# Regrouping the sample-state outer-product updates into four four-bank units and rescheduling them among the late gate projections and the triangular-inverse merge chain

A Trainium2 kernel in raw Bass, reviewed for correctness before it was run.

## The reference

~~~python
import jax, jax.numpy as jnp
from jax import lax
import numpy as np
D_MODEL = 1024
BATCH = 1
SEQ = 256
DEPTH = 1
DEC_BATCH = 8
DEC_SEQ = 4
PAST_LEN = 2048
PAGE_SIZE = 128
POOL_WINDOWS = (2, 4, 8, 16)
POOL_GROUPS = len(POOL_WINDOWS)
POOL_GROUP_DIM = 128
POOL_DIM = POOL_GROUPS * POOL_GROUP_DIM
POOL_BUF = max(POOL_WINDOWS) - 1
N_HEADS = 8
HEAD_DK = 128
HEAD_DV = 128
QK_DIM = N_HEADS * HEAD_DK
V_DIM = N_HEADS * HEAD_DV
CONV_WIDTH = 4
CONV_DIM = 2 * QK_DIM + V_DIM
DELTA_CHUNK = 64
N_GROUPS = 4
EXPERTS_PER_GROUP = 8
N_EXPERTS = N_GROUPS * EXPERTS_PER_GROUP
TOP_K = 2
D_EXPERT = 256
IN_DIM = POOL_DIM + CONV_DIM + 2 * N_HEADS + V_DIM + 2 * D_MODEL
SPLITS = [int(s) for s in np.cumsum([POOL_DIM, CONV_DIM, N_HEADS, N_HEADS, V_DIM, D_MODEL])]
EPS = 1e-6
kernel_name = 'hybrid_pool_gdn_hmoe_step'
def rmsnorm(x, w):
    xf = x.astype(jnp.float32)
    y = xf * lax.rsqrt(jnp.mean(xf * xf, axis=-1, keepdims=True) + EPS)
    return (y * w.astype(jnp.float32)).astype(x.dtype)
def l2norm(x):
    xf = x.astype(jnp.float32)
    return xf * lax.rsqrt(jnp.sum(xf * xf, axis=-1, keepdims=True) + EPS)
def pool_mix(u, buf, pos0, w_pool, pool_scale):
    B, T, _ = u.shape
    ext = jnp.concatenate([buf.astype(u.dtype), u], axis=1)
    cs = jnp.cumsum(ext.astype(jnp.float32), axis=1)
    cs = jnp.pad(cs, ((0, 0), (1, 0), (0, 0)))
    pos = pos0 + jnp.arange(T)
    means = []
    for gi, win in enumerate(POOL_WINDOWS):
        sl = slice(gi * POOL_GROUP_DIM, (gi + 1) * POOL_GROUP_DIM)
        s = cs[:, POOL_BUF + 1:POOL_BUF + 1 + T, sl] - cs[:, POOL_BUF + 1 - win:POOL_BUF + 1 - win + T, sl]
        cnt = jnp.minimum(win, pos + 1).astype(jnp.float32)
        means.append(s / cnt[None, :, None])
    pooled = jnp.stack(means, axis=2) - u.astype(jnp.float32).reshape(B, T, POOL_GROUPS, POOL_GROUP_DIM)
    y = jnp.einsum('btgc,gcd->btgd', pooled.astype(u.dtype), w_pool)
    y = y * pool_scale.reshape(POOL_GROUPS, POOL_GROUP_DIM)
    return y.reshape(B, T, POOL_DIM), ext[:, -POOL_BUF:]
def causal_conv(u, buf, w_conv):
    T = u.shape[1]
    ext = jnp.concatenate([buf.astype(u.dtype), u], axis=1)
    out = ext[:, 0:T] * w_conv[0]
    for j in range(1, CONV_WIDTH):
        out = out + ext[:, j:j + T] * w_conv[j]
    return jax.nn.silu(out), ext[:, -(CONV_WIDTH - 1):]
def gated_delta_chunked(q, k, v, g, beta, s0, chunk):
    B, T, H, DK = q.shape
    DV = v.shape[-1]
    n = T // chunk
    f32 = jnp.float32
    def blocks(a):
        a = a.astype(f32).reshape((B, n, chunk) + a.shape[2:])
        return jnp.moveaxis(a, 2, 3)
    q = blocks(q) * DK ** -0.5
    k = blocks(k)
    v = blocks(v)
    g = blocks(g)
    beta = blocks(beta)
    G = jnp.cumsum(g, axis=-1)
    idx = jnp.arange(chunk)
    causal = idx[:, None] >= idx[None, :]
    strict = idx[:, None] > idx[None, :]
    decay = jnp.exp(jnp.where(causal, G[..., :, None] - G[..., None, :], -jnp.inf))
    kb = k * beta[..., None]
    A = jnp.einsum('bnhid,bnhjd->bnhij', kb, k) * decay * strict
    eye = jnp.eye(chunk, dtype=f32)
    t_inv = lax.linalg.triangular_solve(eye + A, jnp.broadcast_to(eye, A.shape),
                                        left_side=True, lower=True, unit_diagonal=True)
    w = jnp.einsum('bnhij,bnhjd->bnhid', t_inv, kb * jnp.exp(G)[..., None])
    u = jnp.einsum('bnhij,bnhjd->bnhid', t_inv, v * beta[..., None])
    q_dec = q * jnp.exp(G)[..., None]
    a_qk = jnp.einsum('bnhid,bnhjd->bnhij', q, k) * decay
    g_last = G[..., -1]
    k_dec = k * jnp.exp(g_last[..., None] - G)[..., None]
    def step(S, xs):
        w_c, u_c, qd_c, aqk_c, kd_c, gl_c = xs
        v_new = u_c - jnp.einsum('bhcd,bhde->bhce', w_c, S)
        o_c = jnp.einsum('bhcd,bhde->bhce', qd_c, S) + jnp.einsum('bhij,bhje->bhie', aqk_c, v_new)
        S = S * jnp.exp(gl_c)[..., None, None] + jnp.einsum('bhcd,bhce->bhde', kd_c, v_new)
        return S, o_c
    xs = (jnp.moveaxis(w, 1, 0), jnp.moveaxis(u, 1, 0), jnp.moveaxis(q_dec, 1, 0),
          jnp.moveaxis(a_qk, 1, 0), jnp.moveaxis(k_dec, 1, 0), jnp.moveaxis(g_last, 1, 0))
    S, o = lax.scan(step, s0.astype(f32), xs)
    o = jnp.moveaxis(jnp.moveaxis(o, 0, 1), 3, 2).reshape(B, T, H, DV)
    return o, S
def hier_moe(h, w_router_group, b_router_group, w_router_expert, b_router_expert, w_gate, w_up, w_down):
    hf = h.astype(jnp.float32)
    lg = hf @ w_router_group.astype(jnp.float32) + b_router_group.astype(jnp.float32)
    p_group = jax.nn.softmax(lg, axis=-1)
    gsel = jnp.argmax(lg, axis=-1)
    pg = jnp.take_along_axis(p_group, gsel[..., None], axis=-1)
    le = jnp.einsum('btd,dge->btge', hf, w_router_expert.astype(jnp.float32)) + b_router_expert.astype(jnp.float32)
    le_sel = jnp.take_along_axis(le, gsel[..., None, None], axis=2)[..., 0, :]
    top_v, top_i = lax.top_k(le_sel, TOP_K)
    w_k = jax.nn.softmax(top_v, axis=-1) * pg
    expert_id = gsel[..., None] * EXPERTS_PER_GROUP + top_i
    combine = jnp.sum(jax.nn.one_hot(expert_id, N_EXPERTS, dtype=jnp.float32) * w_k[..., None], axis=-2)
    a = jnp.einsum('btd,edf->btef', h, w_gate)
    b = jnp.einsum('btd,edf->btef', h, w_up)
    act = jax.nn.silu(a) * b * combine[..., None].astype(h.dtype)
    return jnp.einsum('btef,efd->btd', act, w_down)
def trunk_layer(x, pool_buf, conv_buf, s0, pos0, chunk, norm1_w, w_in, w_pool, pool_scale, w_conv, a_log,
                dt_bias, o_norm_w, w_branch_pool, w_branch_delta, w_out, norm2_w, w_router_group,
                b_router_group, w_router_expert, b_router_expert, w_gate, w_up, w_down):
    B, T, _ = x.shape
    f32 = jnp.float32
    h = rmsnorm(x, norm1_w)
    proj = jnp.einsum('btd,de->bte', h, w_in)
    u_pool, u_qkv, b_raw, a_raw, z, gate_pool, gate_delta = jnp.split(proj, SPLITS, axis=-1)
    y_pool, pool_buf_new = pool_mix(u_pool, pool_buf, pos0, w_pool, pool_scale)
    qkv, conv_buf_new = causal_conv(u_qkv, conv_buf, w_conv)
    q, k, v = jnp.split(qkv, [QK_DIM, 2 * QK_DIM], axis=-1)
    q = l2norm(q.reshape(B, T, N_HEADS, HEAD_DK))
    k = l2norm(k.reshape(B, T, N_HEADS, HEAD_DK))
    v = v.reshape(B, T, N_HEADS, HEAD_DV)
    beta = jax.nn.sigmoid(b_raw.astype(f32))
    g = -jnp.exp(a_log.astype(f32)) * jax.nn.softplus(a_raw.astype(f32) + dt_bias.astype(f32))
    o, s_new = gated_delta_chunked(q, k, v, g, beta, s0, chunk)
    o = rmsnorm(o, o_norm_w) * jax.nn.silu(z.reshape(B, T, N_HEADS, HEAD_DV).astype(f32))
    y_delta = o.reshape(B, T, V_DIM).astype(x.dtype)
    branch_pool = jnp.einsum('btc,cd->btd', y_pool, w_branch_pool)
    branch_delta = jnp.einsum('btc,cd->btd', y_delta, w_branch_delta)
    merged = jax.nn.sigmoid(gate_pool) * branch_pool + jax.nn.sigmoid(gate_delta) * branch_delta
    x = x + jnp.einsum('btd,de->bte', merged, w_out)
    x = x + hier_moe(rmsnorm(x, norm2_w), w_router_group, b_router_group, w_router_expert,
                     b_router_expert, w_gate, w_up, w_down)
    return x, pool_buf_new, conv_buf_new, s_new.astype(x.dtype)
def setup_inputs(seed: int = 0) -> dict:
    key = jax.random.key(seed)
    ks = jax.random.split(key, 28)
    f32 = jnp.float32
    L = DEPTH
    def nrm(k, shape, scale):
        return jax.random.normal(k, shape, f32) * scale
    dt = jax.random.uniform(ks[11], (L, N_HEADS), f32, 0.001, 0.1)
    return {
        'x_prompt': nrm(ks[0], (BATCH, SEQ, D_MODEL), 1.0),
        'x_sample': nrm(ks[1], (DEC_BATCH, DEC_SEQ, D_MODEL), 1.0),
        'cache_pool': nrm(ks[2], (L, DEC_BATCH, POOL_BUF, POOL_DIM), 1.0),
        'cache_conv': nrm(ks[3], (L, DEC_BATCH, CONV_WIDTH - 1, CONV_DIM), 1.0),
        'state_delta': nrm(ks[4], (L, DEC_BATCH, N_HEADS, HEAD_DK, HEAD_DV), 0.3),
        'norm1_w': 1.0 + nrm(ks[5], (L, D_MODEL), 0.02),
        'w_in': nrm(ks[6], (L, D_MODEL, IN_DIM), D_MODEL ** -0.5),
        'w_pool': nrm(ks[7], (L, POOL_GROUPS, POOL_GROUP_DIM, POOL_GROUP_DIM), POOL_GROUP_DIM ** -0.5),
        'pool_scale': 1.0 + nrm(ks[8], (L, POOL_DIM), 0.1),
        'w_conv': nrm(ks[9], (L, CONV_WIDTH, CONV_DIM), CONV_WIDTH ** -0.5),
        'a_log': jnp.log(jax.random.uniform(ks[10], (L, N_HEADS), f32, 1.0, 16.0)),
        'dt_bias': jnp.log(jnp.expm1(dt)),
        'o_norm_w': 1.0 + nrm(ks[12], (L, HEAD_DV), 0.02),
        'w_branch_pool': nrm(ks[13], (L, POOL_DIM, D_MODEL), POOL_DIM ** -0.5),
        'w_branch_delta': nrm(ks[14], (L, V_DIM, D_MODEL), V_DIM ** -0.5),
        'w_out': nrm(ks[15], (L, D_MODEL, D_MODEL), D_MODEL ** -0.5),
        'norm2_w': 1.0 + nrm(ks[16], (L, D_MODEL), 0.02),
        'w_router_group': nrm(ks[17], (L, D_MODEL, N_GROUPS), D_MODEL ** -0.5),
        'b_router_group': nrm(ks[18], (L, N_GROUPS), 0.01),
        'w_router_expert': nrm(ks[19], (L, D_MODEL, N_GROUPS, EXPERTS_PER_GROUP), D_MODEL ** -0.5),
        'b_router_expert': nrm(ks[20], (L, N_GROUPS, EXPERTS_PER_GROUP), 0.01),
        'w_gate': nrm(ks[21], (L, N_EXPERTS, D_MODEL, D_EXPERT), D_MODEL ** -0.5),
        'w_up': nrm(ks[22], (L, N_EXPERTS, D_MODEL, D_EXPERT), D_MODEL ** -0.5),
        'w_down': nrm(ks[23], (L, N_EXPERTS, D_EXPERT, D_MODEL), D_EXPERT ** -0.5),
        'final_norm_w': 1.0 + nrm(ks[24], (D_MODEL,), 0.02),
    }
def reference(x_prompt, x_sample, cache_pool, cache_conv, state_delta, norm1_w, w_in, w_pool, pool_scale,
              w_conv, a_log, dt_bias, o_norm_w, w_branch_pool, w_branch_delta, w_out, norm2_w,
              w_router_group, b_router_group, w_router_expert, b_router_expert, w_gate, w_up, w_down,
              final_norm_w):
    B, T = x_prompt.shape[0], x_prompt.shape[1]
    dt = x_prompt.dtype
    xp, xs = x_prompt, x_sample
    pool_p, conv_p, delta_p, pool_s, conv_s, delta_s = [], [], [], [], [], []
    for layer in range(DEPTH):
        lp = (norm1_w[layer], w_in[layer], w_pool[layer], pool_scale[layer], w_conv[layer], a_log[layer],
              dt_bias[layer], o_norm_w[layer], w_branch_pool[layer], w_branch_delta[layer], w_out[layer],
              norm2_w[layer], w_router_group[layer], b_router_group[layer], w_router_expert[layer],
              b_router_expert[layer], w_gate[layer], w_up[layer], w_down[layer])
        xp, pb, cb, sb = trunk_layer(
            xp, jnp.zeros((B, POOL_BUF, POOL_DIM), dt), jnp.zeros((B, CONV_WIDTH - 1, CONV_DIM), dt),
            jnp.zeros((B, N_HEADS, HEAD_DK, HEAD_DV), jnp.float32), 0, min(DELTA_CHUNK, T), *lp)
        pool_p.append(pb)
        conv_p.append(cb)
        delta_p.append(sb)
        xs, pb, cb, sb = trunk_layer(
            xs, cache_pool[layer], cache_conv[layer], state_delta[layer], PAST_LEN, xs.shape[1], *lp)
        pool_s.append(pb)
        conv_s.append(cb)
        delta_s.append(sb)
    y_prompt = rmsnorm(xp, final_norm_w)
    y_sample = rmsnorm(xs, final_norm_w)
    return (y_prompt, y_sample, jnp.stack(pool_p), jnp.stack(conv_p), jnp.stack(delta_p),
            jnp.stack(pool_s), jnp.stack(conv_s), jnp.stack(delta_s))
_drawn_inputs = setup_inputs
def setup_inputs(seed=0):
    import zlib
    import numpy as np
    out = dict(_drawn_inputs(seed))
    spreads = {}
    factors = {'b_router_expert': 5.374, 'final_norm_w': 2.856}
    for name, (base, spread) in spreads.items():
        noise = np.random.default_rng([zlib.crc32(name.encode()), seed]).standard_normal(out[name].shape)
        drawn = base * np.exp(spread * noise) if base else spread * noise
        out[name] = __import__('jax').numpy.asarray(drawn.astype(out[name].dtype))
    for name, factor in factors.items():
        out[name] = (out[name] * factor).astype(out[name].dtype)
    return out
~~~

## The kernel before

This version passed the check below.

Parts that the change does not touch are left out, as marked.

~~~python
from contextlib import ExitStack
import concourse.bass as bass
from concourse import mybir
F32 = mybir.dt.float32
I32 = mybir.dt.int32
U32 = mybir.dt.uint32
ALU = mybir.AluOpType
ACT = mybir.ActivationFunctionType
AX = mybir.AxisListType
P = 128
D = 1024
KD = D // P
TP = 256
BD, TD = 8, 4
TS = BD * TD
T = TP + TS
TILES = [P, P, TS]
NT = len(TILES)
H = 8
DK = 128
NG = 4
PBUF = 15
CW = 4
NQKV = 3 * H
POOL_C, QKV_C = 0, NG * P
AB_C = QKV_C + NQKV * P
Z_C = AB_C + 2 * H
GATE_C = Z_C + H * P
NE, NGR, EPG = 32, 4, 8
FE = 256
QE = 4
CAP = P // QE
ROUNDS = -(-T // CAP)
QUADS = NE // QE
MORE_MAX = (ROUNDS - 1) * QUADS // 2
FAR = 1.0e6
NEVER = -1.0e30
LOW = -3.0e38
RW = 8 + NE
EPS = 1e-6
SLOT = 8 * 256
RA = 6
PROJ = ([QKV_C + P * c for c in range(NQKV)] + [POOL_C + P * g for g in range(NG)]
        + [Z_C + P * h for h in range(H)] + [GATE_C + P * m for m in range(2 * KD)])
N_V, N_POOL, N_Z, N_GATE, N_PROJ = 2 * H, NQKV, NQKV + NG, NQKV + NG + H, len(PROJ)
IN_ITEMS = N_PROJ // 2
BP_ITEMS, BD_ITEMS, WO_ITEMS = 2, 4, 4
A_ITEMS = IN_ITEMS + BP_ITEMS + BD_ITEMS + WO_ITEMS
ARENA = 50560
CE = CW - 1 + TP
EW = CE + BD * (CW - 1 + TD)
PE0 = PBUF + TP
EPW = PE0 + BD * (PBUF + TD)
NACC = EW - (CW - 1)
RAWC = CE - (CW - 1)
RAWN = EW - RAWC
LEAD_GATES = 9
Z_AHEAD = 2
LATE_GATES = range(N_GATE + LEAD_GATES, N_PROJ)
TILE, HALF = 32, P // 2
BESIDE = 2
N_MERGE, N_YEV = 10, 5
BP_AT = {2 * d + 2: d for d in range(KD)}
OSQ = [n + 3 for n in range(2 * H)]
SQUARES = 2 * H + 2
SET = 4
UNITS = [(j, p, half) for j in range(2) for p in range(2) for half in range(2)]
DIAG_AT = (N_GATE + 2) // 2 + RA - 1
EVEN_GATES, ODD_GATES = (8, 9, 11, 12), (2, 3, 4, 5)
UPS, DOWNS = (13, 14, 15, 6), (7, 10, 0, 1)
N_SLOTS = 16
WO_STEPS = [(2, None)] + [(t, j) for t in range(2) for j in range(WO_ITEMS)]
LAST_STEP = len(WO_STEPS) - 1
ORDER = (2, 0, 1)
LOGIT_BANK, RANK_BANK = {2: 6, 0: 7, 1: 6}, {2: 6, 0: 7, 1: 7}
ROW_BANK = (5, 6, 7, 2)
PIECES = [(0, 0), (1, 0), (0, 1), (1, 1), (2, None)]
NY = len(PIECES)
PEEL = 2
FIRST_TURNS, TURN = 1 + NT + 2, 1 + 2 + 1 + NT
def hybrid_step(nc, x_prompt, x_sample, cache_pool, cache_conv, state_delta, norm1_w, w_in, w_pool,
                pool_scale, w_conv, a_log, dt_bias, o_norm_w, w_branch_pool, w_branch_delta, w_out,
# ... lines 83 to 87 left out
    def dram(name, shape, dt=F32):
        return nc.dram_tensor(name, shape, dt, kind="Internal").ap()
# ... lines 90 to 94 left out
    a_image, a_blocks = image("a_image")
    x_image = dram("x_image", (P, 2 * H * TILE))
    with ExitStack() as ctx:
        def sb(name, shape, dt=F32):
            return ctx.enter_context(nc.sbuf_tensor(name, shape, dt))
        def sem(name):
            return ctx.enter_context(nc.semaphore(name))
        ps = [ctx.enter_context(nc.psum_tensor(f"ps{i}", [P, 512], F32)) for i in range(8)]
# ... lines 103 to 112 left out
        AT = low.take(2 * H * P).rearrange("p (g i) -> p g i", i=P)
        X = low.take(2 * H * P)
        XT = low.take(2 * H * P).rearrange("p (g i) -> p g i", i=P)
# ... lines 116 to 133 left out
        E = [high.take(EW) for _ in range(3)]
        EP = [high.take(EPW) for _ in range(2)]
        C = [high.take(NACC) for _ in range(2)]
        high.take(2 * T)
        sq_room = arena[:, RA * SLOT + 2 * 2 * H * P:RA * SLOT + 4 * 2 * H * P]
        SQ = [sq_room[:, T * j:T * (j + 1)] for j in range(8)]
# ... lines 140 to 154 left out
        RB = high.take(3 * TP).rearrange("p (r t) -> p r t", r=3)
# ... lines 156 to 162 left out
        triU = high.take(P)
        lower = high.take(TILE)
        above = high.take(P)
        causal4, strict4, eye4, bmask4 = high.take(TS), high.take(TS), high.take(TS), high.take(BD)
# ... lines 167 to 174 left out
        room = wk.take(3 * H * TS)
        rbd = room[0:TS].rearrange("p (g r j i) -> p g r j i", g=SET, r=3, j=2)
        def quads(v):
            return v.rearrange("p (j e) -> p j e", j=2)
        Rq, oq, tmpq = [quads(room[:, 2 * P * i:2 * P * i + 2 * P]) for i in range(3)]
        Dq, aqq, Nq, tq, IAq, N2q, TTq = [quads(wk.take(2 * TS)) for _ in range(7)]
        kq, vnq = quads(wk.take(2 * P)), quads(wk.take(2 * P))
        vx = rb_room4.rearrange("p (b e) -> p b e", b=BD)
        zb = X.rearrange("p (g r n) -> p g r n", g=SET, r=2)
        zb_at = RA * SLOT + 2 * H * P
        assert wk.at <= work1, (wk.at, work1)
        eye4_16 = eye4[:, 0:2 * H]
        def by_tile(v, n):
            return v.rearrange("p (g c) -> p g c", c=n)
        Xc, Yt = by_tile(X[:, 0:2 * H * TILE], TILE), by_tile(X[:, 6 * H * TILE:8 * H * TILE], TILE)
        half = by_tile(X[:, 2 * H * TILE:6 * H * TILE], HALF)
        X64, Y64 = half[0:HALF], half[HALF:P]
        XTc = by_tile(arena[:, work0 + 256:work0 + 256 + 2 * H * TILE], TILE)
        rbf = RB.rearrange("p r t -> p (r t)")
        R = [rbf[:, 0:P], rbf[:, P:2 * P]]
# ... lines 195 to 199 left out
        def scal(*dims):
# ... lines 201 to 205 left out
            assert scat[0] <= 768
            if len(dims) == 2:
                v = v.rearrange("p (a b) -> p a b", a=dims[0])
            return v
# ... lines 210 to 219 left out
        NQ = 7
# ... lines 221 to 243 left out
        G = b.take(NT * P).rearrange("p (n s) -> p n s", n=NT)
        back = b.take(T)
        assert b.at <= work0 and len(slots) == N_SLOTS
        b = Cut(work0)
        x2p = b.take(2 * D).rearrange("p (n k q) -> p n k q", n=2, k=KD)
# ... lines 249 to 298 left out
        S = Sems()
# ... lines 300 to 313 left out
        X_IN = {0: S["x_in"], 1: S["x_in1"], 2: S["x_in2"]}
        block = ctx.enter_context(nc.Block())
        @block.sync
        def _(sp):
# ... lines 318 to 320 left out
            def diagonal_blocks():
# ... lines 322 to 333 left out
                sp.wait_ge(S["sd_pe"], 2)
                sp.dma_start(X[:, 0:2 * H * TILE], x_image).then_inc(S["diag"], 16)
            for i in range(A_ITEMS):
                if i >= RA:
# ... lines 338 to 352 left out
                if i == RA + 15:
                    sp.wait_ge(S["memsets"], 1)
                    sp.dma_start(x_image, X[:, 0:2 * H * TILE]).then_inc(S["diag"], 16)
                if i == DIAG_AT:
                    diagonal_blocks()
# ... lines 358 to 411 left out
        def _(pool):
# ... lines 413 to 497 left out
            def row_masks():
                for i, v in enumerate((g_, brk, rqk[:, :, 0:H])):
                    mask = U4[:, :] if i == 0 else ident[0:TS, 0:TS]
                    by_set = v[0:TS, 2, :].rearrange("p (j g) -> p g j", g=SET)
                    nc.gpsimd.tensor_tensor(rbd[:, :, i], mask.unsqueeze(1).unsqueeze(1).to_broadcast([TS, SET, 2, TS]),
                                            by_set.unsqueeze(3).to_broadcast([TS, SET, 2, TS]), ALU.mult).then_inc(S["decrb"], 1)
            def own_columns(j):
                for g in range(SET):
# ... lines 506 to 512 left out
            for h in range(H):
# ... lines 514 to 524 left out
                if h == 2:
                    nc.gpsimd.memset(XT, 0.0).then_inc(S["memsets"], 1)
            pool.wait_ge(S["sd_pe"], 1)
            own_columns(1)
            pool.wait_ge(S["sd_pe"], 2)
            nc.gpsimd.memset(X[:, 2 * H * TILE:6 * H * TILE], 0.0).then_inc(S["memsets"], 1)
            pool.wait_ge(S["sub_done"], 1)
            for h in range(H):
                nc.gpsimd.tensor_tensor(state[h], state[h], eGd[:, h, :].unsqueeze(2).to_broadcast([P, BD, P]),
                                        ALU.mult).then_inc(S["sd_mul"], 1)
            pool.wait_ge(S["sd_out"], 16 * H)
            fill(strU[:, :], P, [[1, P]], -1, -1, ALU.is_ge)
# ... lines 537 to 570 left out
        def _(act):
# ... lines 572 to 584 left out
            def load_states(j):
                for h in range(SET * j, SET * j + SET):
                    act.dma_start(state[h], state_delta[0, :, h].rearrange("b k v -> k b v")).then_inc(S[f"s_in{j}"], 16)
            act.wait_ge(S["xn"], 1)
            nc.scalar.activation(t4[:, 0, 0:1], t4[:, 0, 0:1], ACT.Sqrt)
# ... lines 590 to 725 left out
            def inner_copies():
                act.wait_ge(S["merge"], 1)
                act.wait_ge(S["memsets"], 4)
                for i in range(2):
                    own = slice(TILE * i, TILE * i + TILE)
                    nc.scalar.activation(X64[own, :, own], Xc[own], ACT.Copy).then_inc(S["xt_ev"], 1)
            def y_middle():
                act.wait_ge(S["y_pe"], 2)
                for i in (3, 1):
                    own = slice(TILE * i, TILE * i + TILE)
                    nc.scalar.activation(flat(Yt[own]), ps[2][own, :], ACT.Copy).then_inc(S["y_ev"], 1)
            def y_outer():
                act.wait_ge(S["y_pe"], 3)
                nc.scalar.activation(flat(Y64[:, 0:H]), ps[2][HALF:P, :], ACT.Copy).then_inc(S["y_ev"], 1)
            def outer_back():
                act.wait_ge(S["xx_pe"], 3)
                nc.scalar.activation(XT[0:HALF, 0:H, HALF:P], by_tile(ps[3][0:HALF, :], HALF), ACT.Copy,
                                     scale=-1.0).then_inc(S["merge"], 1)
            for i, chained in enumerate((None, inner_copies, y_middle, None, y_outer, outer_back, None)):
                if i != 1 and chained:
# ... lines 746 to 762 left out
            def scan_o(n):
                c, h = divmod(n, H)
                act.wait_ge(S["o_pe"], n + 1)
                src = ps[5][:, 0:P]
                nc.scalar.activation(oTok[:, c, h * P:(h + 1) * P], src, ACT.Copy, scale=rqk[:, c, h:h + 1])
                o_square(src, c, h)
            act.wait_ge(S["decdve"], 9)
            for j in range(2):
                o_square(oq[:, j], 2, j)
            for n in range(2 * H + 1):
                if n < 2 * H:
                    scan_vn(n)
                if n >= 1:
                    scan_o(n - 1)
                if n < H:
                    act.wait_ge(S["sdn_dve"], 4 * (n // 2) + 4)
                    act.dma_start(new_delta_sample[0, :, n].rearrange("b k v -> k b v"), state[n]).then_inc(S["sd_out"], 16)
            act.wait_ge(S["s_ev"], 2 * H)
            act.dma_start(new_delta_prompt[0, 0].rearrange("h k v -> k h v"), St).then_inc(S["out_dma"], 16)
            act.wait_ge(S["mean_sq"], NT + 1)
            nc.scalar.activation(orr, orr, ACT.Sqrt).then_inc(S["root"], 1)
            act.wait_ge(S["y_done"], 6)
            for n in range(2):
                act.dma_start(x2[:, n, :], x_rows[n]).then_inc(S["x_in"], 16)
            for j in range(4):
                act.dma_start(x2s[TS * j:TS * j + TS, :], x_rows[2][:, 256 * j:256 * j + 256]).then_inc(S["x_in"], 16)
            def norm_rows(full_to, packed_to, w, done):
                act.dma_start(full_to, w.partition_broadcast(P)).then_inc(S[done], 16)
                for j in range(4):
                    act.dma_start(packed_to[TS * j:TS * j + TS, :],
                                  w[256 * j:256 * j + 256].partition_broadcast(TS)).then_inc(S[done], 16)
# ... lines 794 to 812 left out
            def scale_rows(t):
# ... lines 814 to 817 left out
                nc.scalar.activation(v, v, ACT.Copy, scale=rs1[:, t:t + 1]).then_inc(S["xp"], 1)
            for n in range(len(WO_STEPS)):
                if n >= 1:
                    flip_evac(n - 1)
# ... lines 822 to 859 left out
            for i in range(PEEL):
                for u in range(2):
                    quad_acts(i, u)
                if i == 0:
                    act.wait_ge(S["xp_pool"], len(WO_STEPS))
                    norm_rows(fnb, fnbs, final_norm_w, "nb_in")
            act.wait_ge(S["route"], 1)
# ... lines 867 to 872 left out
            nc.scalar.activation(t4[:, 0, 0:1], t4[:, 0, 0:1], ACT.Sqrt)
            for j, (t, half) in enumerate(PIECES):
                act.wait_ge(S["m_yadd"], end * (2 * NY) + (j + 1 - NY))
                src = x2s if t == 2 else x2[:, t, 512 * half:512 * half + 512]
                n = src.shape[1]
                to = lead[:, t:t + 1] if half == 0 else tail_sq[:, t:t + 1]
                nc.scalar.activation(dn[:, 0:n] if t == 2 else xgT_room[:, n * j:n * j + n], src, ACT.Square,
                                     accum_out=to).then_inc(S["wo_sq"], 1)
# ... lines 881 to 886 left out
        def _(pe):
# ... lines 888 to 1018 left out
            QUAD = [slice(TS * g, TS * g + TS) for g in range(SET)]
            def sample_rows():
                pe.wait_ge(S["decrb"], 3)
                pe.wait_ge(S["wp_ev"], NG)
                for g, own in enumerate(QUAD):
                    mm(ps[7][own, 0:6 * TS], ones[0:TS, 0:TS], rbd[:, g].rearrange("p r j i -> p (r j i)"), start=True, stop=True)
                for h in range(H):
                    j, g = divmod(h, SET)
                    at = 6 * TS + 2 * TS * j
                    last = mm(ps[7][QUAD[g], at:at + 2 * TS].rearrange("p (r t) -> p r t", r=2), qkvT[:, H + h, TP:T],
                              qkvT[:, h:h + H + 1:H, TP:T], start=True, stop=True)
                last.then_inc(S["dec_pe"], 1)
            def sample_tiles(n, at, w, left, right):
                pe.wait_ge(S["decdve"], n)
                for j in range(2):
                    for g, own in enumerate(QUAD):
                        last = mm(ps[7][own, at + w * j:at + w * j + w], left[own, j, :], right(own, j), start=True, stop=True)
                last.then_inc(S["dec_pe"], 1)
            def state_products(j):
                pe.wait_ge(S["newp_ev"], 2)
                pe.wait_ge(S["zb"], j + 1)
                pe.wait_ge(S[f"s_in{j}"], 16 * SET)
                for i in range(2):
                    for b_ in range(BD):
                        for g, own in enumerate(QUAD):
                            at = 2 * P * i + P * j
                            last = mm(ps[2][own, at:at + P], zb[:, g, i, TS * b_:TS * b_ + TS], state[SET * j + g][:, b_, :],
                                      start=(b_ == 0), stop=(b_ == BD - 1))
                last.then_inc(S["sd_pe"], 1)
            def sample_flips():
                pe.wait_ge(S["decdve"], 5)
                for i, c in enumerate((2 * H, H)):
                    for h in range(H):
                        j, g = divmod(h, SET)
                        at = 2 * P * i + P * j
                        last = mm(ps[7][QUAD[g], at:at + P], qkvT[:, c + h, TP:T], ident, start=True, stop=True)
                last.then_inc(S["dec_pe"], 1)
            pe.wait_ge(S["silu"], 3 * NQKV)
# ... lines 1057 to 1068 left out
                if h == 5:
                    sample_flips()
            proj(N_Z + Z_AHEAD + H)
            state_products(1)
            for n in range(N_GATE + 3, N_GATE + LEAD_GATES):
                proj(n)
                if n == N_GATE + 3:
                    sample_tiles(7, 0, P, TTq, lambda own, j: Rq[own, j, :])
                if n == N_GATE + 4:
                    sample_tiles(8, 2 * P, P, aqq, lambda own, j: vnq[own, j, :])
            TILES_AT = [slice(TILE * i, TILE * i + TILE) for i in range(4)]
            def share(k):
                at = [2 * H * (k + i - BESIDE) // (KD - BESIDE) for i in range(2)]
                return range(at[0], at[1])
            def state_unit(u):
                j, p, half = UNITS[u]
                pe.wait_ge(S["vx_done"], j + 1)
                if u == 0:
                    pe.wait_ge(S["decdve"], 9)
                else:
                    pe.wait_ge(S["sdn_dve"], 2 * u)
                for i in range(2):
                    own = QUAD[2 * p + i]
                    last = mm(ps[6 + i][:, :], kq[own, j, :], vx[own, 4 * half:4 * half + 4, :].rearrange("p b e -> p (b e)"),
                              start=True, stop=True)
                last.then_inc(S["sdn_pe"], 1)
            def inner_y(k):
                if k == BESIDE:
                    pe.wait_ge(S["diag"], 16 * 19)
                    pe.wait_ge(S["prep_done"], H)
                for g in share(k):
                    for own in TILES_AT:
                        last = mm(ps[3][own, TILE * g:TILE * g + TILE], AT[own, g, own], Xc[own, g, :], start=True, stop=True)
                if k == KD - 1:
                    last.then_inc(S["y_pe"], 1)
            def inner_xx(k):
                if k == BESIDE:
                    pe.wait_ge(S["y_ev"], 1)
                    pe.wait_ge(S["xt_ev"], 1)
                for g in share(k):
                    for own in TILES_AT:
                        last = mm(ps[4][own, TILE * g:TILE * g + TILE], XTc[own, g, :], Yt[own, g, :], start=True, stop=True)
                if k == KD - 1:
                    last.then_inc(S["xx_pe"], 1)
            def middle_y(k):
                if k == BESIDE:
                    pe.wait_ge(S["merge"], 1)
                for g in share(k):
                    for a, b_ in ((0, 1), (2, 3)):
                        last = mm(ps[2][TILES_AT[b_], TILE * g:TILE * g + TILE], AT[TILES_AT[a], g, TILES_AT[b_]],
                                  Xc[TILES_AT[a], g, :], start=True, stop=True)
                if k == KD - 1:
                    last.then_inc(S["y_pe"], 1)
            def middle_xx(k):
                if k == BESIDE:
                    pe.wait_ge(S["y_ev"], 3)
                    pe.wait_ge(S["merge"], 5)
                for g in share(k):
                    for a, b_ in ((0, 1), (2, 3)):
                        own = TILES_AT[b_]
                        mm(ps[4][TILES_AT[a], TILE * g:TILE * g + TILE], Yt[own, g, :], XT[own, g, own], start=True, stop=True)
                    own = TILES_AT[1]
                    last = mm(ps[3][own, TILE * g:TILE * g + TILE], XT[own, g, own], Yt[own, g, :], start=True, stop=True)
                if k == KD - 1:
                    last.then_inc(S["xx_pe"], 1)
            def outer_y(k):
                if k == BESIDE:
                    pe.wait_ge(S["merge"], 6)
                    pe.wait_ge(S["xt_ev"], 3)
                for g in share(k):
                    last = mm(ps[(2, 5)[g // H]][HALF:P, HALF * (g % H):HALF * (g % H) + HALF], AT[0:HALF, g, HALF:P], X64[:, g, :],
                              start=True, stop=True)
                if k == KD - 1:
                    last.then_inc(S["y_pe"], 1)
            def outer_xx(k):
                if k == BESIDE:
                    pe.wait_ge(S["merge"], 8)
                    pe.wait_ge(S["y_ev"], N_YEV)
                for g in share(k):
                    last = mm(ps[3 + g // H][0:HALF, HALF * (g % H):HALF * (g % H) + HALF], Y64[:, g, :], XT[HALF:P, g, HALF:P],
                              start=True, stop=True)
                if k == KD - 1:
                    last.then_inc(S["xx_pe"], 1)
            for i, chained in enumerate((inner_y, inner_xx, middle_y, middle_xx, outer_y, outer_xx, None)):
                proj(LATE_GATES[i], chained)
                state_unit(i)
            state_unit(len(UNITS) - 1)
            def scan_a(n):
                c, h = divmod(n, H)
                if n >= 2:
                    pe.wait_ge(S["kd_done"], n - 1)
                if n == 1:
                    pe.wait_ge(S["merge"], N_MERGE)
                bank = ps[2 + n % 2]
                flip(bank[:, 0:P], qkvT[:, 2 * H + h, P * c:P * c + P], P)
                last = flip(bank[:, P:2 * P], qkvT[:, H + h, P * c:P * c + P], P)
                if c == 1:
                    pe.wait_ge(S["s_ev"], h + 1)
                    last = mm(bank[:, 2 * P:3 * P], qkvT[:, H + h, P:TP], St[:, h, :], start=True, stop=True)
                last.then_inc(S["vt_pe"], 1)
            def scan_b(n):
                c, h = divmod(n, H)
                pe.wait_ge(S["R_done"], n + 1)
                if n == 0:
                    pe.wait_ge(S["merge"], N_MERGE)
                if n >= 1:
                    pe.wait_ge(S["vn_ev"], n)
                mm(ps[4][:, 0:P], XT[:, 2 * h + c, :], R[n % 2], start=True, stop=True).then_inc(S["vn_pe"], 1)
            def scan_c(n):
                c, h = divmod(n, H)
# ... lines 1179 to 1199 left out
                    last = mm(ps[1][:, 0:T], w[:, k, P * (d % 4):P * (d % 4) + P], ypT[:, k, :],
                              start=(k == 0), stop=(k == NG - 1))
                last.then_inc(S["bp_pe"], 1)
            pe.wait_ge(S["proj_free"], free[N_PROJ - 1])
            for n in range(2 * H + 2):
                if n < 2 * H:
                    scan_a(n)
                if 1 <= n < 2 * H + 1:
                    scan_b(n - 1)
                if n >= 2:
                    scan_c(n - 2)
                if n in BP_AT:
                    branch_pool(BP_AT[n])
            pe.wait_ge(S["s_ev"], 2 * H)
            pe.wait_ge(S["bp_dve"], KD)
            pe.wait_ge(S["sdn_dve"], 2 * len(UNITS))
            for j in range(2):
                for t, m in enumerate(TILES):
                    pe.wait_ge(S["on"], t + 1)
                    if j == 0 and t == 0:
                        pe.wait_ge(S["osq"], SQUARES)
                    bank = ps[2 + NT * j + t]
                    if t == 2:
                        last = flip(bank[:, 0:P], oq[:, j], P)
                    for q in range(4 if t < 2 else 0):
                        h = 4 * j + q
                        last = flip(bank[:, q * m:(q + 1) * m], oTok[0:m, t, h * P:(h + 1) * P], m)
                    last.then_inc(S["ot_pe"], 1)
            pe.wait_ge(S["y_done"], 6)
            for d in range(KD):
                item = IN_ITEMS + BP_ITEMS + d // 2
# ... lines 1231 to 1299 left out
            def sample_squares(n):
                if n == 1:
                    pe.wait_ge(S["wo_sq"], 1)
                else:
                    pe.wait_ge(S["wo_sq"], len(WO_STEPS) + NY)
                mm(ps[7][:, 0:1], same_tok[:, :], oss[:, 2, 0:1] if n == 1 else tail_sq[:, 2:3],
                   start=True, stop=True).then_inc(S["ssq_pe"], 1)
            for n in range(len(WO_STEPS)):
                if n == 0:
                    for j in range(WO_ITEMS):
# ... lines 1310 to 1380 left out
            def quad_products(i, u, final=False):
# ... lines 1382 to 1405 left out
                loaded(DOWNS, i, u)
                for half in range(2):
                    for c in range(2):
                        for e in range(QE):
                            w = slots[DOWNS[e]].rearrange("p (c n) -> p c n", c=2)
                            last = mm(ps[5 + half][CAP * e:CAP * e + CAP, :], actT[u][:, c, CAP * e:CAP * e + CAP],
                                      w[:, c, 512 * half:512 * half + 512], start=(c == 0), stop=(c == 1))
                    last.then_inc(S[f"m_dn{half}"], 1)
                pe.wait_ge(S["m_back"], q + 1)
                pe.wait_ge(S["m_dnA"], q + 1)
                for j, (t, half) in enumerate(PIECES):
                    bank = ps[4 if (NY * u + j) % 2 else 7]
                    wait_from(S["m_yadd"], q * NY + (j - 1))
# ... lines 1419 to 1441 left out
        def _(dve):
            V = nc.vector
# ... lines 1444 to 1499 left out
            for n in range(NQKV):
# ... lines 1501 to 1556 left out
                if n == N_V + 5:
# ... lines 1558 to 1568 left out
                    link(V.tensor_tensor(qsrc[0:TS, NQ - 1, :], rq[0:TS, 2, :], t1[0:TS, 2, :], ALU.mult))
                    for g in range(SET):
                        own = slice(TS * g, TS * g + TS)
                        link(V.tensor_copy(q4[own], qsrc[0:TS, :, g::SET]))
                        for to, src in ((causal4, U4[:, :]), (strict4, S4[:, :]), (bmask4, bmask[0:TS, :])):
                            link(V.tensor_copy(to[own, :], src))
# ... lines 1575 to 1636 left out
                    link(V.tensor_tensor(Nq, over_sets(eye4), Nq, ALU.subtract))
                    V.tensor_tensor(TTq, Nq, here, ALU.add).then_inc(S["decdve"], 1)
            def sample_keys():
                dve.wait_ge(S["dec_pe"], 5)
                link(V.tensor_tensor(Rq, quads(ps[7][:, 0:2 * P]), spread(beta4, P, P), ALU.mult))
                V.tensor_tensor(kq, quads(ps[7][:, 2 * P:4 * P]), spread(kds4, P, P), ALU.mult).then_inc(S["decdve"], 1)
            def sample_values():
                dve.wait_ge(S["sd_pe"], 2)
                link(V.tensor_tensor(tmpq, quads(ps[2][:, 2 * P:4 * P]), spread(nber4, P, P), ALU.mult))
                link(V.tensor_tensor(oq, quads(ps[2][:, 0:2 * P]), spread(qs4, P, P), ALU.mult))
                V.tensor_tensor(Rq, Rq, tmpq, ALU.add).then_inc(S["decdve"], 1)
                dve.wait_ge(S["dec_pe"], 6)
                last_as(V.tensor_copy(vnq, quads(ps[7][:, 0:2 * P])), "decdve", 8)
            def spread_v(j):
                if j >= 1:
                    dve.wait_ge(S["sdn_pe"], 4 * j)
                V.tensor_tensor(vx, vnq[:, j, :].unsqueeze(1).to_broadcast([P, BD, P]), spread(bmask4, P, P),
                                ALU.mult).then_inc(S["vx_done"], 1)
            def sample_output():
                dve.wait_ge(S["dec_pe"], 7)
                V.tensor_tensor(oq, oq, quads(ps[7][:, 2 * P:4 * P]), ALU.add).then_inc(S["decdve"], 1)
            def state_adds(u):
                j, p, half = UNITS[u]
                dve.wait_ge(S["sd_mul"], SET * j + 2 * p + 2)
                dve.wait_ge(S["sdn_pe"], u + 1)
                for i in range(2):
                    v = state[SET * j + 2 * p + i][:, 4 * half:4 * half + 4, :].rearrange("p b e -> p (b e)")
                    V.tensor_tensor(v, v, ps[6 + i][:, :], ALU.add).then_inc(S["sdn_dve"], 1)
            dve.wait_ge(S["silu"], 3 * NQKV)
            dve.wait_ge(S["small_ev"], 4)
            dve.wait_ge(S["wp_pe"], NG)
            for h in range(H):
                prep(h)
                if h == 0:
                    sample_decay()
                if h == 1:
                    sample_masked()
                if 2 <= h <= 4:
                    sample_inverse(h - 2)
                if h == 5:
                    sample_keys()
            sample_values()
            spread_v(0)
            dve.wait_ge(S["diag"], 16 * 10)
            dve.wait_ge(S["memsets"], 1 + 1)
# ... lines 1682 to 1688 left out
                ins = V.tensor_reduce(xd[:, i, 0:i], pr, AX.X, ALU.add)
                if i < 15:
                    link(ins)
            ins.then_inc(S["sub_done"], 1)
            sample_output()
            def tiles_flipped():
                dve.wait_ge(S["diag"], 16 * 19)
                V.transpose(XTc.rearrange("p g c -> p (g c)"), X[:, 0:2 * H * TILE]).then_inc(S["xt_ev"], 1)
            def inner_merge():
                dve.wait_ge(S["y_pe"], 1)
                V.tensor_tensor(Yt, by_tile(ps[3][:, :], TILE), lower.unsqueeze(1).to_broadcast([P, 2 * H, TILE]),
                                ALU.mult).then_inc(S["y_ev"], 1)
                state_adds(0)
                dve.wait_ge(S["xx_pe"], 1)
                V.tensor_tensor(Xc, Xc, by_tile(ps[4][:, :], TILE), ALU.subtract).then_inc(S["merge"], 1)
                dve.wait_ge(S["memsets"], 4)
                dve.wait_ge(S["merge"], 1)
                for i in (3, 1, 2, 0):
                    own = slice(TILE * i, TILE * i + TILE)
                    V.transpose(XT[own, :, own], Xc[own]).then_inc(S["merge"], 1)
            def negated(to, src):
                V.tensor_scalar(to, src, -1.0, None, ALU.mult).then_inc(S["merge"], 1)
            def middle_merge():
                dve.wait_ge(S["xx_pe"], 2)
                negated(X64[TILE:HALF, :, 0:TILE], by_tile(ps[3][TILE:HALF, :], TILE))
                for i in (2, 0):
                    own = slice(TILE * i, TILE * i + TILE)
                    negated(XT[own, :, TILE * i + TILE:TILE * i + 2 * TILE], by_tile(ps[4][own, :], TILE))
            def outer_merge():
                dve.wait_ge(S["y_pe"], 3)
                V.tensor_copy(Y64[:, H:2 * H].rearrange("p g c -> p (g c)"), ps[5][HALF:P, :]).then_inc(S["y_ev"], 1)
                state_adds(4)
                dve.wait_ge(S["xx_pe"], 3)
                negated(XT[0:HALF, H:2 * H, HALF:P], by_tile(ps[4][0:HALF, :], HALF))
            tiles_flipped()
            inner_merge()
            state_adds(1)
            state_adds(2)
            middle_merge()
            state_adds(3)
            spread_v(1)
            outer_merge()
            for u in range(5, len(UNITS)):
                state_adds(u)
            def scan_r(n):
                c, h = divmod(n, H)
                dve.wait_ge(S["vt_pe"], n + 1)
                bank = ps[2 + n % 2]
                if n >= 2:
                    dve.wait_ge(S["vn_pe"], n - 1)
                    dve.wait_ge(S["s_pe"], n - 1)
                ins = V.tensor_scalar(R[n % 2], bank[:, 0:P], beta[:, c, h:h + 1], None, ALU.mult)
                if c == 1:
                    link(ins)
                    ins = V.scalar_tensor_tensor(R[n % 2], bank[:, 2 * P:3 * P], nber[:, c, h:h + 1], R[n % 2],
                                                 ALU.mult, ALU.add)
                ins.then_inc(S["R_done"], 1)
                V.tensor_scalar(kd[n % 2], bank[:, P:2 * P], kds[:, c, h:h + 1], None, ALU.mult).then_inc(S["kd_done"], 1)
            def scan_s(n):
# ... lines 1748 to 1755 left out
            def branch_pool(d):
                dve.wait_ge(S["bp_pe"], d + 1)
                V.scalar_tensor_tensor(gT[:, d, :], gT[:, d, :], 1.0, ps[1][:, 0:T], ALU.add, ALU.mult).then_inc(S["bp_dve"], 1)
            dve.wait_ge(S["merge"], N_MERGE)
            dve.wait_ge(S["proj_free"], free[N_PROJ - 1])
            for n in range(2 * H + 2):
# ... lines 1762 to 1830 left out
            def seat_rows(t, seats):
                link(V.tensor_scalar(G[:, t, :], column_no[:, :], seats[:, t, 0:1], None, ALU.is_equal))
                return V.scalar_tensor_tensor(G[:, t, :], column_no[:, :], seats[:, t, 1:2], G[:, t, :], ALU.is_equal, ALU.add)
            for n in range(len(WO_STEPS)):
                step_evac(n)
                if n == 1:
# ... lines 1837 to 1847 left out
                if n == 7:
                    lead_sum(1)
            dve.wait_ge(S["h2_t"], len(WO_STEPS))
            V.tensor_copy(h2T[:, KD - 2:KD, P:2 * P], ps[2 + LAST_STEP % 2][:, 0:256].rearrange("p (c t) -> p c t", c=2)).then_inc(S["h2_last"], 1)
            row_scale(1)
# ... lines 1853 to 1896 left out
            def quad_acts(i, u, final=False):
# ... lines 1898 to 1913 left out
                V.tensor_copy(dn[:, 512:1024], ps[6][:, :]).then_inc(S["m_dnV"], 1)
                for j, (t, half) in enumerate(PIECES):
                    bank = ps[4 if (NY * u + j) % 2 else 7]
                    dve.wait_ge(S["m_y"], q * NY + (j + 1))
                    v = x2s if t == 2 else x2[:, t, 512 * half:512 * half + 512]
                    V.tensor_tensor(v, v, bank[:, 0:v.shape[1]], ALU.add).then_inc(S["m_yadd"], 1)
                if final:
# ... lines 1921 to 1935 left out
            def fin_scale(t):
# ... lines 1937 to 1939 left out
                else:
                    dve.wait_ge(S["wo_sq"], len(WO_STEPS) + 3 + t)
                    V.tensor_scalar(rs1[:, t:t + 1], tail_sq[:, t:t + 1], 1.0 / D, lead[:, t:t + 1], ALU.mult,
                                    ALU.add).then_inc(S["z_dve"], 1)
            def fin_rows(t):
# ... lines 1945 to 1947 left out
                V.scalar_tensor_tensor(v, v, rs1[:, t:t + 1], w, ALU.mult, ALU.mult).then_inc(S["fin_y"], 1)
            dve.wait_ge(S["wo_sq"], len(WO_STEPS) + 2)
            link(V.tensor_scalar(lead, lead, 1.0 / D, EPS, ALU.mult, ALU.add))
            dve.wait_ge(S["nb_in"], 16 * 10)
# ... lines 1952 to 1957 left out
_INS = ['x_prompt', 'x_sample', 'cache_pool', 'cache_conv', 'state_delta', 'norm1_w', 'w_in', 'w_pool', 'pool_scale',
# ... lines 1959 to 1961 left out
_OUTS = [(1, TP, D), (BD, TD, D), (1, 1, PBUF, NG * P), (1, 1, CW - 1, NQKV * P), (1, 1, H, DK, DK),
         (1, BD, PBUF, NG * P), (1, BD, CW - 1, NQKV * P), (1, BD, H, DK, DK)]
def kernel(**inputs):
# ... lines 1965 to 1970 left out
    for name in _INS:
        a = _np.ascontiguousarray(inputs[name])
        arrays[f"in_{name}_dram"] = a
        args.append(nc.dram_tensor(f"in_{name}_dram", a.shape, _mybir.dt.from_np(a.dtype), kind="ExternalInput").ap())
    for i, shape in enumerate(_OUTS):
        args.append(nc.dram_tensor(f"out_{i}_dram", shape, _mybir.dt.float32, kind="ExternalOutput").ap())
# ... lines 1977 to 1980 left out
~~~

## The change

The per-head state updates of the decode samples ran as eight units of two matmuls, each on banks 6 and 7. They become four units of four matmuls, one per 32-row tile of the array, each into its own PSUM bank. The extra banks are borrowed from the inverse chain (2, 3, 4, 5) in the gaps when that chain does not hold them. `middle_xx` moves from bank 4 to bank 2, the `sdn_dve` and `sdn_pe` counts are rescaled, and `spread_v(1)` moves earlier on VectorE.

~~~diff
--- before.py
+++ after.py
@@ -63,9 +63,11 @@
 BP_AT = {2 * d + 2: d for d in range(KD)}
 OSQ = [n + 3 for n in range(2 * H)]
 SQUARES = 2 * H + 2
 SET = 4
-UNITS = [(j, p, half) for j in range(2) for p in range(2) for half in range(2)]
+UNITS = [(j, half) for j in range(2) for half in range(2)]
+UNIT_BANKS = ((6, 7, 2, 5), (6, 7, 5, 3), (6, 7, 5, 4), (6, 7, 2, 5))
+UNIT_AT = {0: 0, 1: 1, 2: 2, 5: 3}
 DIAG_AT = (N_GATE + 2) // 2 + RA - 1
 EVEN_GATES, ODD_GATES = (8, 9, 11, 12), (2, 3, 4, 5)
 UPS, DOWNS = (13, 14, 15, 6), (7, 10, 0, 1)
 N_SLOTS = 16
@@ -774,9 +776,9 @@
                     scan_vn(n)
                 if n >= 1:
                     scan_o(n - 1)
                 if n < H:
-                    act.wait_ge(S["sdn_dve"], 4 * (n // 2) + 4)
+                    act.wait_ge(S["sdn_dve"], 8 * (n // SET) + 8)
                     act.dma_start(new_delta_sample[0, :, n].rearrange("b k v -> k b v"), state[n]).then_inc(S["sd_out"], 16)
             act.wait_ge(S["s_ev"], 2 * H)
             act.dma_start(new_delta_prompt[0, 0].rearrange("h k v -> k h v"), St).then_inc(S["out_dma"], 16)
             act.wait_ge(S["mean_sq"], NT + 1)
@@ -1080,17 +1082,16 @@
             def share(k):
                 at = [2 * H * (k + i - BESIDE) // (KD - BESIDE) for i in range(2)]
                 return range(at[0], at[1])
             def state_unit(u):
-                j, p, half = UNITS[u]
+                j, half = UNITS[u]
                 pe.wait_ge(S["vx_done"], j + 1)
                 if u == 0:
                     pe.wait_ge(S["decdve"], 9)
                 else:
-                    pe.wait_ge(S["sdn_dve"], 2 * u)
-                for i in range(2):
-                    own = QUAD[2 * p + i]
-                    last = mm(ps[6 + i][:, :], kq[own, j, :], vx[own, 4 * half:4 * half + 4, :].rearrange("p b e -> p (b e)"),
+                    pe.wait_ge(S["sdn_dve"], SET * u)
+                for g, own in enumerate(QUAD):
+                    last = mm(ps[UNIT_BANKS[u][g]][:, :], kq[own, j, :], vx[own, 4 * half:4 * half + 4, :].rearrange("p b e -> p (b e)"),
                               start=True, stop=True)
                 last.then_inc(S["sdn_pe"], 1)
             def inner_y(k):
                 if k == BESIDE:
@@ -1112,8 +1113,9 @@
                     last.then_inc(S["xx_pe"], 1)
             def middle_y(k):
                 if k == BESIDE:
                     pe.wait_ge(S["merge"], 1)
+                    pe.wait_ge(S["sdn_dve"], SET)
                 for g in share(k):
                     for a, b_ in ((0, 1), (2, 3)):
                         last = mm(ps[2][TILES_AT[b_], TILE * g:TILE * g + TILE], AT[TILES_AT[a], g, TILES_AT[b_]],
                                   Xc[TILES_AT[a], g, :], start=True, stop=True)
@@ -1122,19 +1124,21 @@
             def middle_xx(k):
                 if k == BESIDE:
                     pe.wait_ge(S["y_ev"], 3)
                     pe.wait_ge(S["merge"], 5)
+                    pe.wait_ge(S["sdn_dve"], 2 * SET)
                 for g in share(k):
                     for a, b_ in ((0, 1), (2, 3)):
                         own = TILES_AT[b_]
-                        mm(ps[4][TILES_AT[a], TILE * g:TILE * g + TILE], Yt[own, g, :], XT[own, g, own], start=True, stop=True)
+                        mm(ps[2][TILES_AT[a], TILE * g:TILE * g + TILE], Yt[own, g, :], XT[own, g, own], start=True, stop=True)
                     own = TILES_AT[1]
                     last = mm(ps[3][own, TILE * g:TILE * g + TILE], XT[own, g, own], Yt[own, g, :], start=True, stop=True)
                 if k == KD - 1:
                     last.then_inc(S["xx_pe"], 1)
             def outer_y(k):
                 if k == BESIDE:
-                    pe.wait_ge(S["merge"], 6)
+                    pe.wait_ge(S["merge"], 8)
+                    pe.wait_ge(S["sdn_dve"], 3 * SET)
                     pe.wait_ge(S["xt_ev"], 3)
                 for g in share(k):
                     last = mm(ps[(2, 5)[g // H]][HALF:P, HALF * (g % H):HALF * (g % H) + HALF], AT[0:HALF, g, HALF:P], X64[:, g, :],
                               start=True, stop=True)
@@ -1150,10 +1154,10 @@
                 if k == KD - 1:
                     last.then_inc(S["xx_pe"], 1)
             for i, chained in enumerate((inner_y, inner_xx, middle_y, middle_xx, outer_y, outer_xx, None)):
                 proj(LATE_GATES[i], chained)
-                state_unit(i)
-            state_unit(len(UNITS) - 1)
+                if i in UNIT_AT:
+                    state_unit(UNIT_AT[i])
             def scan_a(n):
                 c, h = divmod(n, H)
                 if n >= 2:
                     pe.wait_ge(S["kd_done"], n - 1)
@@ -1211,9 +1215,9 @@
                 if n in BP_AT:
                     branch_pool(BP_AT[n])
             pe.wait_ge(S["s_ev"], 2 * H)
             pe.wait_ge(S["bp_dve"], KD)
-            pe.wait_ge(S["sdn_dve"], 2 * len(UNITS))
+            pe.wait_ge(S["sdn_dve"], SET * len(UNITS))
             for j in range(2):
                 for t, m in enumerate(TILES):
                     pe.wait_ge(S["on"], t + 1)
                     if j == 0 and t == 0:
@@ -1648,21 +1652,21 @@
                 dve.wait_ge(S["dec_pe"], 6)
                 last_as(V.tensor_copy(vnq, quads(ps[7][:, 0:2 * P])), "decdve", 8)
             def spread_v(j):
                 if j >= 1:
-                    dve.wait_ge(S["sdn_pe"], 4 * j)
+                    dve.wait_ge(S["sdn_pe"], 2 * j)
                 V.tensor_tensor(vx, vnq[:, j, :].unsqueeze(1).to_broadcast([P, BD, P]), spread(bmask4, P, P),
                                 ALU.mult).then_inc(S["vx_done"], 1)
             def sample_output():
                 dve.wait_ge(S["dec_pe"], 7)
                 V.tensor_tensor(oq, oq, quads(ps[7][:, 2 * P:4 * P]), ALU.add).then_inc(S["decdve"], 1)
             def state_adds(u):
-                j, p, half = UNITS[u]
-                dve.wait_ge(S["sd_mul"], SET * j + 2 * p + 2)
+                j, half = UNITS[u]
                 dve.wait_ge(S["sdn_pe"], u + 1)
-                for i in range(2):
-                    v = state[SET * j + 2 * p + i][:, 4 * half:4 * half + 4, :].rearrange("p b e -> p (b e)")
-                    V.tensor_tensor(v, v, ps[6 + i][:, :], ALU.add).then_inc(S["sdn_dve"], 1)
+                for g in range(SET):
+                    dve.wait_ge(S["sd_mul"], SET * j + g + 1)
+                    v = state[SET * j + g][:, 4 * half:4 * half + 4, :].rearrange("p b e -> p (b e)")
+                    V.tensor_tensor(v, v, ps[UNIT_BANKS[u][g]][:, :], ALU.add).then_inc(S["sdn_dve"], 1)
             dve.wait_ge(S["silu"], 3 * NQKV)
             dve.wait_ge(S["small_ev"], 4)
             dve.wait_ge(S["wp_pe"], NG)
             for h in range(H):
@@ -1700,8 +1704,10 @@
                                 ALU.mult).then_inc(S["y_ev"], 1)
                 state_adds(0)
                 dve.wait_ge(S["xx_pe"], 1)
                 V.tensor_tensor(Xc, Xc, by_tile(ps[4][:, :], TILE), ALU.subtract).then_inc(S["merge"], 1)
+                spread_v(1)
+                state_adds(1)
                 dve.wait_ge(S["memsets"], 4)
                 dve.wait_ge(S["merge"], 1)
                 for i in (3, 1, 2, 0):
                     own = slice(TILE * i, TILE * i + TILE)
@@ -1712,25 +1718,20 @@
                 dve.wait_ge(S["xx_pe"], 2)
                 negated(X64[TILE:HALF, :, 0:TILE], by_tile(ps[3][TILE:HALF, :], TILE))
                 for i in (2, 0):
                     own = slice(TILE * i, TILE * i + TILE)
-                    negated(XT[own, :, TILE * i + TILE:TILE * i + 2 * TILE], by_tile(ps[4][own, :], TILE))
+                    negated(XT[own, :, TILE * i + TILE:TILE * i + 2 * TILE], by_tile(ps[2][own, :], TILE))
             def outer_merge():
                 dve.wait_ge(S["y_pe"], 3)
                 V.tensor_copy(Y64[:, H:2 * H].rearrange("p g c -> p (g c)"), ps[5][HALF:P, :]).then_inc(S["y_ev"], 1)
-                state_adds(4)
                 dve.wait_ge(S["xx_pe"], 3)
                 negated(XT[0:HALF, H:2 * H, HALF:P], by_tile(ps[4][0:HALF, :], HALF))
             tiles_flipped()
             inner_merge()
-            state_adds(1)
             state_adds(2)
             middle_merge()
+            outer_merge()
             state_adds(3)
-            spread_v(1)
-            outer_merge()
-            for u in range(5, len(UNITS)):
-                state_adds(u)
             def scan_r(n):
                 c, h = divmod(n, H)
                 dve.wait_ge(S["vt_pe"], n + 1)
                 bank = ps[2 + n % 2]
~~~

## The check

The check is the build for the chip, then a run in the instruction-level simulator with its race detector on. The run must end, and the outputs must be finite and agree with the reference within bounds. The ways it can end:

A. it passes
B. a data race: two accesses to the same memory (SBUF, PSUM or DRAM) that nothing orders, a PSUM bank conflict among them
C. a semaphore race: a wait that different increments can meet, or an increment or clear that is not ordered with a wait and can change what the wait sees
D. deadlock or hang: instructions wait on each other for ever, whether the build finds the cycle, the simulator stops, or the run times out
E. NaN or inf turns up in an output or on the way
F. wrong values: finite, but they differ from the reference by more than the check allows
G. a read of memory that was never written or still holds another tile's data, or an access out of bounds
H. the build refuses the kernel: no space, an operand or instruction that the hardware rules do not allow, or a check of the builder such as low-precision accumulation
I. the chip stops the program with an error

## The review, before the run

The main risk is PSUM ownership, since banks 2 to 5 now serve both the state units and the inverse chain. PE order is L0+`inner_y`, unit 0, L1+`inner_xx`, unit 1, L2+`middle_y`, unit 2, L3+`middle_xx`, L4+`outer_y`, L5+`outer_xx`, unit 3, L6, then the scan.

**Counts**
- `sdn_dve` rises by 4 per unit, 16 in all. `SET * u`, `8 * (n // SET) + 8` and the final `SET * len(UNITS)` all match.
- `spread_v(1)` waits `sdn_pe` ≥ 2. Units 0 and 1 are the j=0 readers of `vx`, so the overwrite is safe.
- `sd_mul` ≥ `SET * j + g + 1` covers exactly head `SET*j+g`.
- `merge` still totals 1+4+3+1+1 = 10, and `y_ev` totals 5. ScalarE's `merge` increment needs `xx_pe` 3, so it cannot satisfy `outer_y`'s wait for 8 early.

**Deadlock**
- Unit 1 needs `sdn_dve` 4, from `state_adds(0)`, which precedes `spread_v(1)`.
- Unit 2 needs `vx_done` 2 and `sdn_dve` 8. VectorE supplies both once unit 1 is done.
- `outer_y` needs `sdn_dve` 12 and `merge` 8, and VectorE runs `state_adds(2)` and `middle_merge` with `xx_pe` 2 already reachable.
- `outer_merge` precedes `state_adds(3)`, and unit 3 follows `outer_xx`. No cycle found.

**Banks**
- Unit 0 on 2 and 5: `decdve` 9 follows the `sample_values` reads of bank 2. Earlier uses of bank 5 lie in omitted code. `prep_done` and that same wait should cover them.
- Unit 1 on 3: the `Yt` read precedes `sdn_dve` 4. `middle_xx` reuses bank 3 only after `2 * SET`.
- `middle_y` on 2: it waits `sdn_dve` ≥ 4.
- Unit 2 on 4: the `Xc` subtract precedes `sdn_dve` 8. `outer_xx` comes after `outer_y`'s wait for 12.
- `middle_xx` on 2: `y_ev` 3 retires ScalarE's reads. `outer_y`'s raised `merge` ≥ 8 retires VectorE's reads.
- Unit 3 on 2 and 5: `outer_xx` waited `y_ev` 5, so the ScalarE and VectorE reads of `outer_y`'s output are finished.
- Within a unit the four row tiles write four different banks, so they do not collide with each other.

**Least trusted place: leaving unit 3**
- `UNIT_BANKS[3]` is `(6, 7, 2, 5)`. `state_adds(3)`, now VectorE's last step before the scan, reads `ps[2]` for g=2.
- After unit 3, PE runs proj(L6), waits `proj_free`, and enters `scan_a(0)`. That takes `bank = ps[2 + n % 2]`, which is `ps[2]`, and flips v and k into columns 0:256.
- `scan_a` waits `kd_done` only for n ≥ 2 and `merge` only for n == 1. For n == 0 it has no wait of its own.
- The `proj_free` wait looks like ScalarE's release of the last gate: VectorE itself waits on that count before the scan. In the visible code ScalarE does not wait on `sdn_dve` until the state stores after this point.
- `merge` 10 would not help either, because VectorE's last `merge` increment comes before `state_adds(3)`. PE's next `sdn_dve` wait is after the whole scan.
- So VectorE's read of all 512 columns of `ps[2]` and PE's write of the same bank are unordered. The old final units used only banks 6 and 7, which is why `scan_a(0)` needed no guard.
- L6 may give the adds enough time in practice, leaving values intact, but no semaphore enforces it. The Trainium skill's PSUM page also names a TensorE write beside a VectorE read of one bank and quadrant as a collision.
- Banks 5, 6 and 7 are safer: `scan_b(0)` waits `R_done` 1, which follows `state_adds(3)` on VectorE, and PE's scan use of bank 5 comes after that. Bank 3 waits for `merge` 10.

Shapes, operand slices and arithmetic are unchanged apart from grouping. The full 512 columns of `ps[2]` are written before `middle_merge` reads them.

Chances: A 13%, B 76%, C 2%, D 4%, E 1%, F 2%, G 1%, H 1%, I 0%.
Forecast: B

## The result

The version failed with a data race.

~~~text
PsumBankConflict: PSUM bank conflict (core 0): PE WRITE(ps2) and the earlier DVE READ(ps2) both use PSUM bank 2, partitions 0-31, and nothing orders them: the earlier instruction is DVE instruction #350 and engine PE is only synchronized with DVE instructions through #346. Two engines may not access one 2048-byte PSUM bank within the same 32-partition quadrant at the same time, reads included and whether or not their bytes overlap (here partitions 0-127 on DVE and 0-127 on PE): the bank is one single-ported RAM per partition and the hardware does not arbitrate. On trn2 the NEFF runs to completion and NRT reports TRAINIUM_NC_ERROR_TYPE_PSUM_COLLISION (NRT_EXEC_COMPLETED_WITH_ERR, code 1004), a colliding read can return corrupted data and a colliding Activation or DVE write is mostly dropped; measured for every pairing of a PE write, an Activation read or write and a DVE read or write in one block, clean across quadrants and across banks. Order the two with a semaphore wait, or put them on different banks. (neuron-cc's scheduler fences such pairs, in a pass concourse does not run; Tile serializes the accesses to each PSUM bank.)
Prior Instruction I-5440 : DVE TensorTensor wait:S[sd_mul]>=7 out=[dt.float32@arena_set+45231:[[50560, 128], [1, 512]]] in=[dt.float32@arena_set+45231:[[50560, 128], [1, 512]], dt.float32@ps2_set:[[512, 128], [1, 512]]] op=AluOpType.add  update:S[sdn_dve]++1
Current Instruction I-2818 :  PE Matmult wait:S[proj_free]>=84 out=[dt.float32@ps2_set:[[512, 128], [1, 128]]] in=[dt.float32@arena_set+49199:[[50560, 128], [1, 128]], dt.float32@arena_set+31488:[[50560, 128], [1, 128]]] start_tensor_calc=True stop_tensor_calc=True is_transpose=True tile_size=(128, 128) tile_position=(0, 0) 
~~~

## The repair

A later version passed the same check. Against the failing version:

~~~diff
--- before.py
+++ after.py
@@ -1199,18 +1199,19 @@
                     ring_wait(item)
                 if d >= 1:
                     pe.wait_ge(S["bp_dve"], d)
                 w = slots[item % RA].rearrange("p (k n) -> p k n", k=NG)
                 for k in range(NG):
                     last = mm(ps[1][:, 0:T], w[:, k, P * (d % 4):P * (d % 4) + P], ypT[:, k, :],
                               start=(k == 0), stop=(k == NG - 1))
                 last.then_inc(S["bp_pe"], 1)
             pe.wait_ge(S["proj_free"], free[N_PROJ - 1])
+            pe.wait_ge(S["sdn_dve"], SET * len(UNITS))
             for n in range(2 * H + 2):
                 if n < 2 * H:
                     scan_a(n)
                 if 1 <= n < 2 * H + 1:
                     scan_b(n - 1)
                 if n >= 2:
                     scan_c(n - 2)
                 if n in BP_AT:
                     branch_pool(BP_AT[n])
~~~

## Why

**The fault.** Three pieces of code make it together.

- The new table ends with `UNIT_BANKS = ((6, 7, 2, 5), (6, 7, 5, 3), (6, 7, 5, 4), (6, 7, 2, 5))`, so unit 3 writes banks 6, 7, 2 and 5.
- VectorE now calls `state_adds(3)` after `outer_merge()`, as its last step before the scan.
- PE enters `scan_a(0)`, where `bank = ps[2 + n % 2]` is `ps[2]`. No wait there covers VectorE's read of that bank.

**How the message comes about.**

1. The VectorE instruction waits for `S[sd_mul]>=7`. In `state_adds` that value is `SET * j + g + 1`, so j = 1 and g = 2. The two units with j = 1 are 2 and 3. For g = 2, unit 2 uses bank 5 and unit 3 uses bank 2, so a read of `ps2` belongs to unit 3.
2. The PE instruction waits for `S[proj_free]>=84`, is a transpose, and writes columns 0 to 127 of `ps2`. That is the first instruction of the scan: `flip(bank[:, 0:P], ...)` in `scan_a(0)`, behind `pe.wait_ge(S["proj_free"], free[N_PROJ - 1])`.
3. On PE, unit 3 waits for `sdn_dve` ≥ 12 and is followed by the last late gate projection and the scan. The g = 2 add of unit 3 is increment 15. `scan_a` waits on `kd_done` only for n ≥ 2 and on `merge` only for n == 1.
4. The latest VectorE work that a visible PE wait reaches is the `Y64` copy in `outer_merge`, through `y_ev` ≥ `N_YEV` in `outer_xx`. That copy precedes `state_adds(3)`. The tool agrees: PE is synchronized with VectorE only up to an instruction before the read.

Before the change the units used only banks 6 and 7. The last reads of bank 2 before the scan were those of `outer_y`'s output, which `y_ev` already ordered. The scan therefore needed no guard for bank 2.

**The repair.** It has one line: `pe.wait_ge(S["sdn_dve"], SET * len(UNITS))`, placed before the scan loop. VectorE increments `sdn_dve` once per state add, on the add itself, so 16 means that all four reads of unit 3 have finished. The scan cannot write bank 2 before then.

This is a cure. It puts a real semaphore between the reader and the next writer. It cannot block for ever by any visible line: PE issues unit 3 before it waits, and VectorE reaches `state_adds(3)` before its own scan. The later version passed.

For bank 2 alone a wait for 15 would do (not run); 16 also covers the g = 3 read of bank 5. The older wait for the same value after the scan is now redundant and was left in place.

**Not settled.** The run stopped at this first conflict, so it says nothing of later accesses in the failing version. The pass of the repaired version, which differs by this one line, shows that the check found no other fault once the wait was in. What the added wait costs PE in time was not shown.

## On a chip

It could do harm if the two accesses overlap in time: the Trainium skill's PSUM page says that a TensorE write and a VectorE read of one bank and quadrant raise a collision error, and that the colliding read mostly returns wrong data. The wrong data would go into the samples' new state. If the write lands before the read, the add takes the scan's transposes instead. Which of these happens, if either, depends on the timing of the last gate projection on PE and of the adds on VectorE, which nothing shown measures on a chip.

## The review in hindsight

The review was right in both letter and place. The deciding step was to follow each borrowed bank past the last unit to its next owner: "`scan_a` waits `kd_done` only for n ≥ 2 and `merge` only for n == 1. For n == 0 it has no wait of its own." It then ruled out the waits that might have served by accident: VectorE's last `merge` increment precedes `state_adds(3)`, and the next `sdn_dve` wait on PE comes after the scan.

It also compared with the old code, where banks 6 and 7 made the missing guard harmless. One looser step is "`prep_done` and that same wait should cover them", on the earlier uses of bank 5. The lines needed to close that are left out, and the pass after the one-line repair raised no objection there.

## What to carry to other kernels

When work moves to a different PSUM bank, list that bank's next user after the last borrowed use as well as the users in between, and find the wait that covers the new reader. A first trip that skips its waits (`if n >= 2`, `if n == 1`) relies on whatever ran before the loop, so check that reliance again when the preceding phase changes its banks or its order. Two engines on one bank and quadrant need a semaphore between them even when one or both only read.
